# A change to a kernel

A Trainium2 kernel in Tile for eight cores. Each change is traced through the code before it is run; then its result is given, and at the end why.

## The inputs

From the reference program:

~~~python
D_MODEL = 1024
BATCH = 1
SEQ = 512
DEPTH = 1
DA_HEADS = 4
DA_QK_DIM = 64
DA_V_DIM = 2 * DA_QK_DIM
SB_HEADS = 8
SB_DIM = 64
DIL_PAIRS = ((128, 1), (512, 4), (2048, 16))
DIL_GROUPS = len(DIL_PAIRS)
DIL_HEADS_PER_GROUP = 4
DIL_HEADS = DIL_GROUPS * DIL_HEADS_PER_GROUP
DIL_DIM = 128
N_BRANCHES = 3
Q_BLOCK = 128
D_FF = 4 * D_MODEL
PLE_DIM = 256
REL_BUCKETS = 32
REL_MAX_DIST = 2048
BIAS_HEADS = DA_HEADS + DIL_HEADS
DEEPNORM_ALPHA = (2 * DEPTH) ** 0.25
DEEPNORM_BETA = (8 * DEPTH) ** -0.25
LN_EPS = 1e-5
RMS_EPS = 1e-5
IN_SIZES = (
    DA_HEADS * 2 * DA_QK_DIM, DA_HEADS * 2 * DA_QK_DIM, DA_HEADS * DA_V_DIM,
    SB_HEADS * SB_DIM, SB_HEADS * SB_DIM, SB_HEADS * SB_DIM,
    DIL_HEADS * DIL_DIM, DIL_HEADS * DIL_DIM, DIL_HEADS * DIL_DIM,
    N_BRANCHES * D_MODEL,
)
VALUE_SLOTS = (2, 5, 8)
IN_COLS = sum(IN_SIZES)
DA_OUT = DA_HEADS * DA_V_DIM
SB_OUT = SB_HEADS * SB_DIM
DIL_OUT = DIL_HEADS_PER_GROUP * DIL_DIM
def setup_float32(seed: int = 0) -> dict:
    key = jax.random.key(0)
    ks = jax.random.split(key, 20)
    f32 = jnp.float32
    nrm = lambda k, shape, s: jax.random.normal(k, shape, f32) * s
    col_scale = jnp.concatenate([jnp.full((s,), DEEPNORM_BETA if idx in VALUE_SLOTS else 1.0, f32)
                                 for idx, s in enumerate(IN_SIZES)])
    return {
        "x": nrm(ks[0], (BATCH, SEQ, D_MODEL), 1.0),
        "p": nrm(ks[1], (DEPTH, BATCH, SEQ, PLE_DIM), 1.0),
        "w_in": nrm(ks[2], (DEPTH, D_MODEL, IN_COLS), D_MODEL ** -0.5) * col_scale,
        "da_lambda": nrm(ks[3], (DEPTH, 4, DA_QK_DIM), 0.1),
        "da_norm": 1.0 + nrm(ks[4], (DEPTH, DA_V_DIM), 0.02),
        "w_branch_da": nrm(ks[5], (DEPTH, DA_OUT, D_MODEL), DA_OUT ** -0.5),
        "w_branch_sb": nrm(ks[6], (DEPTH, SB_OUT, D_MODEL), SB_OUT ** -0.5),
        "w_branch_dil": nrm(ks[7], (DEPTH, DIL_OUT, D_MODEL), DIL_OUT ** -0.5),
        "w_out": nrm(ks[8], (DEPTH, D_MODEL, D_MODEL), D_MODEL ** -0.5 * DEEPNORM_BETA),
        "ln1_g": 1.0 + nrm(ks[9], (DEPTH, D_MODEL), 0.02),
        "ln1_b": nrm(ks[10], (DEPTH, D_MODEL), 0.02),
        "w_up": nrm(ks[11], (DEPTH, D_MODEL, D_FF), D_MODEL ** -0.5),
        "w_down": nrm(ks[12], (DEPTH, D_FF, D_MODEL), D_FF ** -0.5 * DEEPNORM_BETA),
        "w_ple_gate": nrm(ks[13], (DEPTH, D_MODEL, D_MODEL), D_MODEL ** -0.5),
        "w_ple": nrm(ks[14], (DEPTH, PLE_DIM, D_MODEL), PLE_DIM ** -0.5 * DEEPNORM_BETA),
        "ln2_g": 1.0 + nrm(ks[15], (DEPTH, D_MODEL), 0.02),
        "ln2_b": nrm(ks[16], (DEPTH, D_MODEL), 0.02),
        "rel_bias": nrm(ks[17], (REL_BUCKETS, BIAS_HEADS), 0.3),
    }
def setup_float32(seed=0):
    import zlib
    import numpy as np
    out = dict(_drawn_inputs(seed))
    spreads = {}
    factors = {'da_lambda': 8.0,
     'da_norm': 22.946,
     'ln1_g': 2.783,
     'ln1_b': 2.817,
     'ln2_g': 8.232,
     'ln2_b': 8.189,
     'w_branch_dil': 3.966}
    for name, (base, spread) in spreads.items():
        noise = np.random.default_rng([zlib.crc32(name.encode()), seed]).standard_normal(out[name].shape)
        drawn = base * np.exp(spread * noise) if base else spread * noise
        out[name] = __import__('jax').numpy.asarray(drawn.astype(out[name].dtype))
    for name, factor in factors.items():
        out[name] = (out[name] * factor).astype(out[name].dtype)
    return out
def setup_inputs():
    return {k: jnp.asarray(v).astype(jnp.bfloat16) for k, v in setup_float32(0).items()}
~~~

## The kernel

This version passes the check below. Parts that the changes do not touch are left out, as marked.

~~~python
import math
import ml_dtypes
import numpy as np
import concourse.bass as bass
from concourse import mybir
from concourse.replica_groups import get_cc_xor_peer_info
BF = mybir.dt.bfloat16
F32 = mybir.dt.float32
ACT = mybir.ActivationFunctionType
ALU = mybir.AluOpType
AX = mybir.AxisListType
ALPHA = 2.0 ** 0.25
NEG = -30000.0
LN_EPS = 1e-5
RMS_EPS = 1e-5
LAM_INIT = 0.8 - 0.6 * math.exp(0.0)
def input_shard_spec():
    c8 = ("core_a", "core_b", "hbm")
    return {
        "p": (None, None, c8, None),
        "w_up": (None, None, c8),
        "w_down": (None, c8, None),
    }
def _bucket(d):
    d = np.maximum(d, 0)
    lr = np.log(np.maximum(d, 1).astype(np.float32) / np.float32(16)) / np.float32(math.log(2048 / 16))
    large = 16 + (lr.astype(np.float32) * np.float32(16)).astype(np.int32)
    return np.where(d < 16, d, np.minimum(large, 31))
def _onehot(dist, valid):
    n = len(dist)
    oh = np.zeros((33, n), np.float32)
    b = np.where(valid, _bucket(dist), 32)
    oh[b, np.arange(n)] = 1.0
    return oh
def _consts():
# ... lines 36 to 39 left out
    mask = np.where(i[:, None] >= i[None, :], NEG, 0.0)
    c = np.concatenate([eye, flip, neg_l, mask], axis=1).astype(ml_dtypes.bfloat16)
    pair = np.where((i[:, None] % 32) == (i[None, :] % 32), 1.0 / 1024, 0.0).astype(np.float32)
    z = np.arange(770)
    d = 511 - z
    oh_da = _onehot(d, d >= 0)
    oh_g0 = _onehot(d, (d >= 0) & (d <= 128))
    oh_nat = np.stack([oh_da, oh_g0], axis=1).astype(ml_dtypes.bfloat16)
    z = np.arange(384)
    s = 255 - z
    oh_g1 = _onehot(2 * s, (s >= 0) & (s % 2 == 0))
    oh_g2 = _onehot(2 * s, (s >= 0) & (s % 8 == 0))
    oh_own = np.concatenate([oh_g1, oh_g2], axis=1).astype(ml_dtypes.bfloat16)
    return c, pair, oh_nat, oh_own
def kernel(tc, ins, outs):
# ... lines 55 to 64 left out
    with (
# ... lines 66 to 68 left out
        tc.psum_pool(name="ps1", bufs=2) as ps1,
        tc.psum_pool(name="ps2", bufs=1) as ps2,
        tc.tile_pool(name="dr", bufs=1, space=bass.MemoryType.DRAM) as dr,
    ):
        def bank(name, shape=(128, 512), dt=F32):
            return ps.tile(list(shape), dt, name=name, tag="pj")
        def small(name, shape=(128, 512), dt=F32):
            return ps1.tile(list(shape), dt, name=name, tag="sm")
        def wide(name):
            return ps2.tile([128, 512], F32, name=name + "a", tag="za"), ps2.tile([128, 1024], F32, name=name + "b", tag="zb")
        x_sb = sb.tile([128, 4, 1024], BF, name="x_sb", tag="B")
        cst = sb.tile([128, 8 * 128], BF, name="cst")
        eye, flip, neg_l, maskn, neg_1, meanm, eye_ah, eye_al = (cst[:, k * 128:(k + 1) * 128] for k in range(8))
        oho = sb.tile([33, 768], BF, name="oho")
        ohn = sb.tile([33, 2, 768], BF, name="ohn", tag="I")
        rbf = sb.tile([33, 16], BF, name="rbf")
        rb4 = sb.tile([33, 4, 4], BF, name="rb4")
        w_sb = sb.tile([128, 8, 3, 64], BF, name="w_sb", tag="H")
# ... lines 87 to 100 left out
        w_da = sb.tile([128, 2, 8, 128], BF, name="w_da", tag="D")
        w_dl = sb.tile([128, 4, 8, 128], BF, name="w_dl", tag="A")
# ... lines 103 to 116 left out
        w_gt = sb.tile([128, 8, 384], BF, name="w_gt", tag="E")
        sp.dma_start(out=w_gt[:], in_=wv[:, :, bass.ds(pid * 384 + 7680, 384)])
        sp.dma_start(out=w_da[:, 0], in_=wv[:, :, bass.ds(head * 128, 128)])
        w_x = [sb.tile([128, 2, 8, 128], BF, name=f"w_x{j}") for j in range(2)]
        wcv = w_in[0].rearrange("(k p) (c n) -> p c k n", p=128, n=512)
        def load_dl(s, g):
            sp.dma_start(out=w_dl[:, s * g], in_=wv[:, :, bass.ds(head * 128 + (3072 + s * 1536 + g * 512), 128)])
        epsc = sb.tile([128, 2], F32, name="epsc")
        pool_e.memset(epsc[:, 0:1], RMS_EPS)
        pool_e.memset(epsc[:, 1:2], LN_EPS)
        sel = sb.tile([2, 2], F32, name="sel")
        sel_d = nc.inline_tensor(np.array([[-1.0, 0.0], [0.0, 1.0]], np.float32), name="c_sel")
        sp.dma_start(out=sel[:], in_=sel_d[:, :])
        onef = sb.tile([1, 1], F32, name="onef")
        pool_e.memset(onef[:], 1.0)
        sb_src = sb.tile([128, 8, 64], BF, name="sb_src")
        sb_rec = sb.tile([128, 8, 64], BF, name="sb_rec")
        da_src = sb.tile([128, 8, 32], BF, name="da_src")
        da_rec = sb.tile([128, 8, 32], BF, name="da_rec")
        dl_src = sb.tile([128, 8, 32], BF, name="dl_src")
        dl_rec = sb.tile([128, 8, 32], BF, name="dl_rec")
        kvx = sb.tile([128, 2, 2, 512], BF, name="kvx")
        g_src = sb.tile([128, 8, 3, 64], BF, name="g_src")
        g_rec = sb.tile([128, 8, 3, 64], BF, name="g_rec")
        x1_src = sb.tile([128, 8, 64], BF, name="x1_src")
        y_all = sb.tile([128, 2, 8, 4, 64], BF, name="y_all")
        st_src = sb.tile([2, 64], BF, name="st_src")
        st_all = sb.tile([128, 8, 64], BF, name="st_all")
        pool_e.memset(st_all[:], 0.0)
        ln1z = sb.tile([128, 8, 128], BF, name="ln1z")
        pool_e.memset(ln1z[:], 0.0)
        c_rec = sb.tile([128, 2, 8, 256], BF, name="c_rec")
        o_src = sb.tile([128, 2, 256], BF, name="o_src")
        o_all = sb.tile([128, 2, 8, 256], BF, name="o_all")
        with tc.collective(
            replica_groups=groups,
            shared_outs=[kvx[:], w_x[0][:], w_x[1][:], sb_rec[:], da_rec[:], dl_rec[:], g_rec[:], y_all[:], st_all[0:2], c_rec[:], o_all[:]],
            sems=16,
        ) as cc:
            def a2a(k, dst, src, pat):
                inc = cc.remote_dma_broadcast_einops(dst, src, remote_sem=cc.sems[k], rearrange=pat)
                cc.wait_inc(cc.sems[k], inc, acquire=[dst])
            def ag(k, dst, src, pat):
                inc = cc.remote_dma_broadcast_einops(dst, src, remote_sem=cc.sems[k], repeat=pat)
                cc.wait_inc(cc.sems[k], inc, acquire=[dst])
            def proj(dst, w, rhs):
                for k in range(8):
                    pe.matmul(dst, lhsT=w[:, k], rhs=rhs[:, k, :], start=(k == 0), stop=(k == 7))
            def projv(dst, xs, lo, w):
                for k in range(8):
                    pe.matmul(dst, lhsT=xs[:, k, lo:lo + 128], rhs=w[:, k, :], start=(k == 0), stop=(k == 7))
            with tc.manual_schedule():
                wz = sb.tile([128, 512], BF, name="wz", tag="F2")
# ... lines 170 to 173 left out
                xT = sb.tile([128, 8, 512], BF, name="xT", tag="C")
                xw = sb.tile([128, 8, 256], BF, name="xw", tag="G")
                for t in range(4):
# ... lines 177 to 179 left out
                    dve.tensor_copy(xT[:, 0:4, t * 128:(t + 1) * 128], tp[:, 0:4, :])
                    act.copy(xT[:, 4:8, t * 128:(t + 1) * 128], tp[:, 4:8, :])
                    pool_e.tensor_copy(xw[:, :, t * 64:(t + 1) * 64], xT[:, :, bass.ds(ppar + t * 128, 64, step=2)])
                for n, w_ in enumerate((w_da[:, 1], w_dl[:, 3])):
                    b_ = bank(f"kv{n}")
                    proj(b_[:], w_, xT)
                    (dve.tensor_copy, act.copy)[n](kvx[:, 0, n], b_[:])
                for arm in tc.SwitchCoreId([mybir.EngineType.Pool]):
                    peer = get_cc_xor_peer_info(arm.logical, 1, node_id_4=arm.node_id_4)
                    cc.remote_dma(kvx[:, 1], kvx[:, 0], remote_sem=cc.sems[14], pid=peer.peer_pid, routing_id=peer.peer_routing_id, dma_engine_mask=peer.peer_dma_mask)
                    cc.wait_inc(cc.sems[14], bin(peer.peer_dma_mask).count("1"), acquire=[kvx[:, 1]])
                ln_s = sb.tile([4, 768], BF, name="ln_s", tag="F")
# ... lines 192 to 199 left out
                ln_d = dr.tile([4, 768], BF, name="ln_d")
# ... lines 201 to 205 left out
                tda = sb.tile([128, 512], BF, name="tda", tag="TD")
                tdl = sb.tile([128, 896], BF, name="tdl")
                sq = sb.tile([64, 512], BF, name="sq")
                sk = sb.tile([64, 512], BF, name="sk")
                sv = sb.tile([128, 4, 64], BF, name="sv")
# ... lines 211 to 226 left out
                w_o = sb.tile([128, 8, 1024], BF, name="w_o")
                wov = ins["w_out"][0].rearrange("(k p) n -> p k n", p=128)
                w_u = sb.tile([128, 8, 512], BF, name="w_u", tag="B")
                def load_br(b, nm):
                    t_ = w_br[b] = sb.tile([128, 4, 1024], BF, name=nm)
                    for k in range(4):
                        sp.dma_start(out=t_[:, k], in_=ins[nm][0].rearrange("(k p) n -> p k n", p=128)[:, k])
                load_br(0, "w_branch_sb")
                lam_t = sb.tile([128, 4, 64], BF, name="lam_t")
                sp.dma_start(out=lam_t[:].rearrange("p a b -> p (a b)"), in_=ins["da_lambda"][0:1].rearrange("o a b -> o (a b)").to_broadcast([128, 256]))
                ng_t = sb.tile([128, 1], BF, name="ng_t")
                with nc.allow_non_contiguous_dma(reason="tiny"):
                    sp.dma_start(out=ng_t[:], in_=ins["da_norm"][0:1, :].rearrange("o f -> f o"))
                p_t = sb.tile([64, 256], BF, name="p_t")
                sp.dma_start(out=p_t[:], in_=ins["p"][0, 0])
                ln1r = sb.tile([16, 128], BF, name="ln1r", tag="Z")
# ... lines 243 to 250 left out
                def gate(j):
                    gp = bank(f"gp{j}")
                    proj(gp[:], w_gt[:, :, j * 128:(j + 1) * 128], xT)
                    return gp
                def gate_act(j, gp):
                    ge = wk.tile([128, 512], F32, name="ge", tag="f32w")
                    act.activation(ge[:], gp[:], ACT.Exp, scale=-1.0)
                    act.activation(ge[:], ge[:], ACT.Ln, bias=1.0)
                    act.activation(g_src[:, :, j, :], ge[:].rearrange("p (s f) -> p s f", s=8), ACT.Exp, scale=-1.0)
                gate_act(0, gate(0))
                za, zb = wide("z")
                zoff = {0: 0, 1: 512, 3: 896, 2: 1024}
                def zslice(o_, n):
                    return za[:, o_:o_ + n] if o_ < 512 else zb[:, o_ - 512:o_ - 512 + n]
                for i in (0, 1, 3, 2):
                    o_, w_ = zoff[i], 512 - 128 * i
                    pe.matmul(zslice(o_, w_), lhsT=sk[:, i * 128:(i + 1) * 128], rhs=sq[:, i * 128:], start=(i != 3), stop=False, skip_group_check=True)
                    pe.matmul(zslice(o_, 128), lhsT=eye, rhs=maskn, start=False, stop=False, skip_group_check=True)
                zm = sb.tile([128, 1280], F32, name="zm", tag="J")
                spb = sb.tile([128, 1280], BF, name="spb")
                parts = (slice(0, 512), slice(512, 1280))
                zp = (za[:, :], zb[:, 0:768])
                for sl, z_ in zip(parts, zp):
                    dve.tensor_scalar_min(zm[:, sl], z_, 30.0)
# ... lines 275 to 280 left out
                for i in range(4):
                    for j in range(i, 4):
                        w_ = 512 - 128 * j
                        o_ = zoff[i] + (j - i) * 128
                        pe.matmul(zslice(o_, w_), lhsT=(neg_l if j == i else neg_1), rhs=spb[:, zoff[j]:zoff[j] + w_], start=False, stop=True, skip_group_check=True)
                aT = sb.tile([128, 1280], BF, name="aT")
                for sl, z_ in zip(parts, zp):
                    act.activation(aT[:, sl], z_, ACT.Exp)
                gate_act(2, gp2)
                dq = sb.tile([128, 256], BF, name="dq")
                dk = sb.tile([128, 2, 512], BF, name="dk")
                dv = sb.tile([128, 4, 128], BF, name="dv")
                lk0 = sb.tile([128, 512], BF, name="lk0")
                lv0 = sb.tile([128, 4, 128], BF, name="lv0")
                vt = sb.tile([128, 2, 512], BF, name="vt", tag="F2")
                xo = sb.tile([128, 8, 64], BF, name="xo")
# ... lines 297 to 317 left out
                for n, dst in enumerate((dv, lv0)):
                    vtp = bank(f"vtp{n}", (128, 4, 128), BF)
                    for t in range(4):
                        pe.transpose(vtp[:, t, :], vt[:, n, t * 128:(t + 1) * 128], eye)
                    (dve.tensor_copy, act.copy)[n](dst[:], vtp[:])
                so = small("so", (128, 4, 64))
                for t in range(4):
# ... lines 325 to 327 left out
                so2 = sb.tile([128, 4, 2, 64], BF, name="so2")
                dve.tensor_copy(so2[:, :, 0, :], so[:])
                act.copy(so2[:, :, 1, :], so[:])
                da_a, da_b = wide("das")
                dview = {(0, 0): (0, 256), (0, 1): (256, 256), (1, 0): (512, 512), (1, 1): (1024, 512)}
                dsl = {}
                for (qt, m), (o_, w_) in dview.items():
                    d_ = dsl[qt, m] = da_a[:, o_:o_ + w_] if qt == 0 else da_b[:, o_ - 512:o_ - 512 + w_]
                    pe.matmul(d_, lhsT=dq[:, qt * 128:(qt + 1) * 128], rhs=dk[:, m, :w_], start=True, stop=True)
                dmx = sb.tile([128, 4], F32, name="dmx")
                dsum = sb.tile([128, 4], F32, name="dsum")
                dpr = sb.tile([128, 1536], BF, name="dpr", tag="J2")
# ... lines 340 to 343 left out
                lq = sb.tile([128, 3, 256], BF, name="lq")
                lk = sb.tile([128, 2, 256], BF, name="lk")
                lv = sb.tile([128, 2, 2, 128], BF, name="lv")
                LS = 128 ** -0.5
                tdl0 = sb.tile([128, 512], BF, name="tdl0", tag="TD")
# ... lines 349 to 360 left out
                lm = sb.tile([128, 2, 64], F32, name="lm")
# ... lines 362 to 367 left out
                ln1 = sb.tile([128, 2, 8], BF, name="ln1")
# ... lines 369 to 371 left out
                ln1f = sb.tile([128, 8], F32, name="ln1f")
# ... lines 373 to 375 left out
                g1x = sb.tile([128, 2, 8, 64], BF, name="g1x", tag="I")
# ... lines 377 to 381 left out
                pT = sb.tile([128, 2, 64], BF, name="pT")
                dve.tensor_copy(pT[:], pT_p[:])
                ls_a, ls_b = wide("dls")
                lsx = (ls_a[:, 0:512], ls_b[:, 0:896])
                segs = [
# ... lines 387 to 397 left out
                lmx = sb.tile([128, 2], F32, name="lmx")
                lsum = sb.tile([128, 2], F32, name="lsum")
                lpr = sb.tile([128, 1408], BF, name="lpr", tag="J")
                dpt = sb.tile([128, 12, 128], BF, name="dpt", tag="PT")
                def dapt(n0, nb):
                    tps = small(f"dpt{n0}", (128, nb, 128), BF)
                    for n in range(nb):
                        pe.transpose(tps[:, n, :], dpr[:, (n0 + n) * 128:(n0 + n + 1) * 128], eye)
                    return tps
                lspan = ((0, 512), (512, 1408))
                def dil_max(qt):
                    dve.tensor_tensor_reduce(lsx[qt], lsx[qt], (tdl0[:], tdl[:])[qt], -1.0, 3.0e38, ALU.add, ALU.min, lmx[:, qt:qt + 1])
                def dil_exp(qt):
                    a, b = lspan[qt]
                    act.activation(lpr[:, a:b], lsx[qt], ACT.Exp, scale=-1.0, bias=lmx[:, qt:qt + 1], accum_out=lsum[:, qt:qt + 1])
                lms = sb.tile([128, 2], F32, name="lms")
                rl = sb.tile([128, 2], F32, name="rl")
                t0_, t1_ = dapt(0, 4), dapt(4, 8)
                dil_max(0)
                dil_exp(0)
                dil_max(1)
                act.copy(dpt[:, 0:4], t0_[:])
                dve.tensor_copy(dpt[:, 4:8], t1_[:, 0:4])
                dve.tensor_copy(dpt[:, 8:12], t1_[:, 4:8])
                dve.reduce_sum(lms[:], lm[:], axis=AX.X)
                dil_exp(1)
                act.activation(lms[:], lms[:], ACT.Exp)
                b_ = bank("lv12", (128, 2, 2, 128))
                for g in range(2):
                    for t in range(2):
                        projv(b_[:, g, t, :], xw, t * 128, w_x[g][:, 1])
                nlam = sb.tile([128, 1], F32, name="nlam")
                dve.tensor_tensor(nlam[:], lms[:, 1:2], lms[:, 0:1], ALU.subtract)
                dve.tensor_scalar_add(nlam[:], nlam[:], -LAM_INIT)
                ng = sb.tile([128, 1], F32, name="ng")
                dve.tensor_scalar_mul(ng[:], ng_t[:], 1.0 - LAM_INIT)
                r_ = sb.tile([128, 4], F32, name="r_")
                dve.reciprocal(r_[:], dsum[:])
                dve.tensor_scalar(r_[:, 1:4:2], r_[:, 1:4:2], nlam[:], None, ALU.mult)
                act.copy(lv[:], b_[:])
                dop = small("dop", (128, 2, 2, 128))
                for qt in range(2):
                    for m in range(2):
                        nb = 2 * (qt + 1)
                        n0 = (4 if qt else 0) + m * nb
                        for n in range(nb):
                            pe.matmul(dop[:, qt, m, :], lhsT=dpt[:, n0 + n, :], rhs=dv[:, n, :], start=(n == 0), stop=(n == nb - 1))
                t1 = sb.tile([128, 2, 128], F32, name="t1")
                of = sb.tile([128, 2, 128], F32, name="of")
                ss = sb.tile([128, 2], F32, name="ss")
                ob = sb.tile([128, 2, 128], BF, name="ob")
                def da_mix(qt):
                    dve.tensor_scalar(t1[:, qt], dop[:, qt, 1], r_[:, 2 * qt + 1:2 * qt + 2], None, ALU.mult)
                    dve.scalar_tensor_tensor(of[:, qt], dop[:, qt, 0], r_[:, 2 * qt:2 * qt + 1], t1[:, qt], ALU.mult, ALU.add)
                def da_sq(qt):
                    act.activation(t1[:, qt], of[:, qt], ACT.Square, accum_out=ss[:, qt:qt + 1])
                lpt = sb.tile([128, 11, 128], BF, name="lpt", tag="J2")
                def dilpt(n0, nb, pool):
                    tps = pool(f"lpt{n0}", (128, nb, 128), BF)
                    for n in range(nb):
                        pe.transpose(tps[:, n, :], lpr[:, (n0 + n) * 128:(n0 + n + 1) * 128], eye)
                    return tps
                tp0, tp4, tp8 = dilpt(0, 4, small), dilpt(4, 4, bank), dilpt(8, 3, bank)
                act.copy(lpt[:, 0:4], tp0[:])
                da_mix(0)
                dve.tensor_copy(lpt[:, 4:8], tp4[:])
                act.copy(lpt[:, 8:11], tp8[:])
                dve.reciprocal(rl[:], lsum[:])
                da_sq(0)
                uv_p, _ = wide("uv")
                def uvmm(ks):
                    for k in ks:
                        pe.matmul(uv_p[:], lhsT=ln1z[:, k], rhs=w_u[:, k, :], start=(k == 0), stop=(k == 7))
                da_mix(1)
                da_sq(1)
                uvmm(range(0, 2))
                act.activation(ss[:], ss[:], ACT.Ln, bias=epsc[:, 0:1], scale=1.0 / 128)
                act.activation(ss[:], ss[:], ACT.Exp, scale=-0.5)
                sbm = sb.tile([128, 4, 64], BF, name="sbm")
                rv = sb_rec[:].rearrange("p (k two) f -> p k two f", two=2)
                pool_e.tensor_copy(sbm[0:64], rv[0:64, :, 0, :])
                pool_e.tensor_copy(sbm[64:128], rv[64:128, :, 1, :])
                dar = da_rec[:].rearrange("p (h two) v -> p h v two", two=2)
                dlr = dl_rec[:].rearrange("p (h two) v -> p h v two", two=2)
                gv = g_rec[:].rearrange("p r j f -> p (r j) f")
                def bmm(b, eps, rhs_, js):
                    for j in js:
                        for k in range(4):
                            pe.matmul(eps[j // 4][:, j % 4, :], lhsT=w_br[b][:, k, j * 128:(j + 1) * 128], rhs=rhs_[:, k], start=(k == 0), stop=(k == 3))
                def branch(b, rhs_, js=range(8)):
                    if b == 0:
                        e_ = bank("ep0", (128, 8, 64))
                        eps = (e_[:, 0:4], e_[:, 4:8])
                    else:
                        eps = (bank(f"ep{b}a", (128, 4, 64))[:], small(f"ep{b}b", (128, 4, 64))[:])
                    mg = sb.tile([128, 8, 64], BF, name=f"mg{b}")
                    bmm(b, eps, rhs_, js)
                    return eps, mg, (1, 0, 2)[b] * 8
                def merge(eps, mg, gb, prev=None):
                    for hf in range(2):
                        hs = slice(hf * 4, hf * 4 + 4)
                        dve.tensor_tensor(mg[:, hs], eps[hf], gv[:, gb + hf * 4:gb + hf * 4 + 4], ALU.mult)
                        if prev is not None:
                            dve.tensor_tensor(mg[:, hs], mg[:, hs], prev[:, hs], ALU.add)
                    return mg
                def wout(mg, jh, kh):
                    for k in range(kh * 4, kh * 4 + 4):
                        for j in range(jh * 4, jh * 4 + 4):
                            pe.matmul(mps[jh][:, j % 4, :], lhsT=w_o[:, k, j * 128:(j + 1) * 128], rhs=mg[:, k, :], start=False, stop=k == 7, skip_group_check=True)
                vs = [lv0[:, 0], lv0[:, 1], lv[:, 0, 0], lv[:, 1, 0],
                      lv0[:, 1], lv0[:, 2], lv0[:, 3], lv[:, 0, 0], lv[:, 0, 1], lv[:, 1, 0], lv[:, 1, 1]]
                lo_ = small("lo", (128, 2, 128))
                for qt, (n0, nb) in enumerate(((0, 4), (4, 7))):
                    for n in range(nb):
                        pe.matmul(lo_[:, qt, :], lhsT=lpt[:, n0 + n, :], rhs=vs[n0 + n], start=(n == 0), stop=(n == nb - 1))
                obl = sb.tile([128, 2, 128], BF, name="obl")
                br0 = branch(0, sbm[:], range(4))
                for qt in range(2):
                    dve.tensor_scalar(obl[:, qt], lo_[:, qt], rl[:, qt:qt + 1], None, ALU.mult)
                pool_e.tensor_copy(w_o[0:1, 4:5, 0:1], obl[0:1, 1:2, 0:1].rearrange("p o f -> p f o"))
                for k in range(4, 5):
                    sp.dma_start(out=w_o[:, k], in_=wov[:, k])
                for qt in range(2):
                    act.mul(ob[:, qt], of[:, qt], ss[:, qt:qt + 1])
                ot = small("lot", (128, 256))
                for qt in range(2):
                    pe.matmul(ot[:, qt * 128:(qt + 1) * 128], lhsT=obl[:, qt], rhs=flip, start=True, stop=True)
                dve.tensor_copy(dl_src[:].rearrange("p a b -> p (a b)"), ot[:])
                a2a(2, dl_rec[:], dl_src[:], "R p S f -> S p R f")
                bmm(0, br0[0], sbm[:], range(4, 8))
                pool_e.tensor_copy(w_o[0:1, 5:8, 0:1], dl_src[0:1, 5:8, 0:1])
                for k in range(5, 8):
                    sp.dma_start(out=w_o[:, k], in_=wov[:, k])
                w_pl = sb.tile([128, 2, 1024], BF, name="w_pl")
                pool_e.tensor_copy(w_pl[0:1, 0:2, 0:1], dl_src[0:1, 0:2, 0:1])
                for k in range(2):
                    sp.dma_start(out=w_pl[:, k], in_=ins["w_ple"][0].rearrange("(k p) n -> p k n", p=128)[:, k])
                ot = small("dot", (128, 256))
                for qt in range(2):
                    pe.matmul(ot[:, qt * 128:(qt + 1) * 128], lhsT=ob[:, qt], rhs=flip, start=True, stop=True)
                act.mul(da_src[:].rearrange("p a b -> p (a b)"), ot[:], ng[:])
                uvmm(range(2, 5))
                a2a(1, da_rec[:], da_src[:], "R p S f -> S p R f")
                mg0 = merge(*br0)
                ln2 = sb.tile([128, 2, 256], BF, name="ln2")
                for qc in range(4):
                    for q, nm in enumerate(("ln2_g", "ln2_b")):
                        sp.dma_start(out=ln2[qc * 32:(qc + 1) * 32, q, :], in_=ins[nm][0:1, qc * 256:(qc + 1) * 256].to_broadcast([32, 256]))
                pair = sb.tile([128, 128], F32, name="pair")
                sp.dma_start(out=pair[:], in_=pair_d[:, :])
                w_us = sb.tile([128, 8, 512], BF, name="w_us", tag="C")
                for k in range(4):
                    act.mul(w_us[:, k], w_u[:, k], ln1f[:, k:k + 1])
                for k in range(4, 8):
                    dve.tensor_scalar(w_us[:, k], w_u[:, k], ln1f[:, k:k + 1], None, ALU.mult)
                def pquarter(dst, lhs, rhs, n, t, ks=None):
                    for k in ks or range(n):
                        for qc in range(4):
                            pe.matmul(dst[qc * 32:(qc + 1) * 32, t * 256:(t + 1) * 256], lhsT=lhs[:, k, t * 32:(t + 1) * 32], rhs=rhs[k][:, qc * 256:(qc + 1) * 256],
                                      start=(k == 0 and t == 0), stop=(k == n - 1), skip_group_check=True)
                br2 = branch(2, dlr)
                mg2 = merge(*br2, mg0)
                mg1 = merge(*branch(1, dar), mg2)
                mps = [bank(f"mp{h}", (128, 4, 64))[:] for h in range(2)]
                for k in range(8):
                    for e in (eye_ah, eye_al):
                        pe.matmul(mps[k // 4][:, k % 4, :], lhsT=e, rhs=xo[:, k, :], start=(k % 4 == 0 and e is eye_ah), stop=False, skip_group_check=True)
                uvmm(range(5, 8))
                uv = sb.tile([128, 512], BF, name="uv")
                act.copy(uv[:], uv_p[:])
                wout(mg1, 0, 0)
                wout(mg1, 0, 1)
                wout(mg1, 1, 0)
                wout(mg1, 1, 1)
                pw = sb.tile([128, 512], BF, name="pw", tag="H")
                y3 = sb.tile([128, 3, 8, 64], BF, name="y3", tag="F2")
                y1, dd, dsq = (y3[:, q] for q in range(3))
                dve.tensor_copy(y1[:, 0:4], mps[0])
                act.copy(y1[:, 4:8], mps[1])
                for hf in range(2):
                    hs = slice(hf * 4, hf * 4 + 4)
                    ag(4 + hf, y_all[:, hf].rearrange("p r k f -> p r (k f)"), y1[:, hs].rearrange("p k f -> p (k f)"), "R p f -> S p R f")
                oza, ozb = wide("oz")
                mu_p = oza[:, 0:64]
                va_p = ozb[:, 0:64]
                for k in range(8):
                    pe.matmul(mu_p, lhsT=meanm, rhs=y1[:, k, :], start=(k == 0), stop=(k == 7))
                for hf in range(2):
                    hs = slice(hf * 4, hf * 4 + 4)
                    dve.tensor_tensor(dd[:, hs], y1[:, hs], mu_p.unsqueeze(1).to_broadcast([128, 4, 64]), ALU.subtract)
                    if hf == 0:
                        act.activation(dsq[:, hs], dd[:, hs], ACT.Square)
                    else:
                        dve.tensor_tensor(dsq[:, hs], dd[:, hs], dd[:, hs], ALU.mult)
                pw_p = small("pw_p")
                pquarter(pw_p, pT, [w_pl[:, 0], w_pl[:, 1]], 2, 0)
                pquarter(pw_p, pT, [w_pl[:, 0], w_pl[:, 1]], 2, 1)
                for k in range(8):
                    pe.matmul(va_p, lhsT=meanm, rhs=dsq[:, k, :], start=(k == 0), stop=(k == 7))
                lnv = sb.tile([128, 64], F32, name="lnv", tag="Z")
                act.activation(lnv[:], va_p, ACT.Ln, bias=epsc[:, 1:2])
                sg2 = sb.tile([2, 64], F32, name="sg2")
                act.activation(sg2[:], lnv[0:2], ACT.Exp, scale=0.5)
                rsb = sb.tile([128, 64], BF, name="rsb")
                act.activation(rsb[:], lnv[:], ACT.Exp, scale=-0.5)
                rs2 = sb.tile([1, 64], F32, name="rs2")
                act.activation(rs2[:], lnv[0:1], ACT.Exp)
                dve.tensor_scalar(sg2[:], sg2[:], sel[:, 1:2], None, ALU.mult)
                dve.scalar_tensor_tensor(st_src[:], mu_p[0:2], sel[:, 0:1], sg2[:], ALU.mult, ALU.add)
                ag(6, st_all[0:2], st_src[:], "R p f -> S p R f")
                act.copy(pw[:], pw_p[:])
                for hf in range(2):
                    hs = slice(hf * 4, hf * 4 + 4)
                    dve.tensor_tensor(dd[:, hs], dd[:, hs], g1x[:, 0, hs], ALU.mult)
                    dve.tensor_tensor(dd[:, hs], dd[:, hs], rsb[:].unsqueeze(1).to_broadcast([128, 4, 64]), ALU.mult)
                    dve.tensor_tensor(x1_src[:, hs], dd[:, hs], g1x[:, 1, hs], ALU.add)
                w_pga = sb.tile([128, 4, 1024], BF, name="w_pga", tag="A")
                w_pgs = [w_pga[:]] + [w_[:].rearrange("p a k n -> p a (k n)") for w_ in w_x]
                w_pg = [w_[:, k] for w_ in w_pgs for k in range(w_.shape[1])]
                for w_ in w_pgs:
                    pool_e.tensor_copy(w_[0:1, :, 0:1], st_all[0:1, 0:w_.shape[1], 0:1])
                wpgv = ins["w_ple_gate"][0].rearrange("(k p) n -> p k n", p=128)
                w_d = sb.tile([128, 4, 1024], BF, name="w_d")
                pool_e.tensor_copy(w_d[0:1, :, 0:1], st_all[0:1, 0:4, 0:1])
                for k in range(4):
                    sp.dma_start(out=w_d[:, k], in_=ins["w_down"][0].rearrange("(k p) n -> p k n", p=128)[:, k])
                for k in range(8):
                    sp.dma_start(out=w_pg[k], in_=wpgv[:, k])
                hid = sb.tile([128, 4, 512], BF, name="hid", tag="D")
                hps = {}
                def up_half(j, hf):
                    if hf == 0:
                        hps[j] = bank(f"hp{j}", (128, 4, 8, 16))
                    for k in range(hf * 4, hf * 4 + 4):
                        pe.matmul(hps[j][:], lhsT=w_us[:, k, j * 128:(j + 1) * 128],
                                  rhs=y_all[:, k // 4, :, k % 4, :].rearrange("p r (b i) -> p b r i", b=4), start=(k == 0), stop=False)
                def up_end(j):
                    hp = hps[j]
                    pe.matmul(hp[:], lhsT=uv[:, j * 128:(j + 1) * 128], rhs=st_all[:].rearrange("p r (b i) -> p b r i", b=4), start=False, stop=True)
                    hpf = hp[:].rearrange("p b r i -> p (b r i)")
                    for hf in range(1 if j < 3 else 2):
                        cs = slice(0, 512) if j < 3 else slice(hf * 256, hf * 256 + 256)
                        hr = wk.tile([128, 512], BF, name="hr", tag="bfw")
                        act.activation(hr[:, cs], hpf[:, cs], ACT.Relu)
                        dve.tensor_tensor(hid[:, j, cs], hr[:, cs], hr[:, cs], ALU.mult)
                for j in range(2):
                    up_half(j, 0)
                for j in range(2):
                    up_half(j, 1)
                    up_end(j)
                for j in range(2, 4):
                    up_half(j, 0)
                    up_half(j, 1)
                    up_end(j)
                c_all = sb.tile([128, 8, 2, 256], BF, name="c_all", tag="B")
                y2 = sb.tile([128, 2, 256], F32, name="y2", tag="G")
                mv = sb.tile([128, 2, 2], F32, name="mv")
                sgf = sb.tile([128, 2, 256], F32, name="sgf", tag="E")
                sgb = sb.tile([128, 2, 256], BF, name="sgb")
                base = sb.tile([128, 2, 256], F32, name="base", tag="PT")
                rq_p = ozb[:, 512:514]
                for t in range(2):
                    for qc in range(4):
                        pe.matmul(rq_p[qc * 32:(qc + 1) * 32, t:t + 1], lhsT=rs2[:, t * 32:(t + 1) * 32], rhs=onef[:], start=True, stop=True, skip_group_check=True)
                rq = sb.tile([128, 2], F32, name="rq")
                dve.tensor_copy(rq[:], rq_p)
                epq = sb.tile([128, 2], F32, name="epq")
                dve.scalar_tensor_tensor(epq[:], rq[:], LN_EPS, rq[:], ALU.mult, ALU.mult)
                arq = sb.tile([128, 2], F32, name="arq")
                dve.tensor_scalar(arq[:], rq[:], ALPHA, None, ALU.mult)
                cpa, cpb = wide("cp")
                cps = (cpa[:, 0:256], cpb[:, 0:256])
                pp = small("pp")
                bp = small("bp")
                abp = wk.tile([128, 512], F32, name="abp", tag="f32w")
                def resid():
                    for t in range(2):
                        for k in range(8):
                            qc, kk = k // 2, k % 2
                            pe.matmul(bp[qc * 32:(qc + 1) * 32, t * 256 + kk * 128:t * 256 + (kk + 1) * 128], lhsT=x1_src[:, k, t * 32:(t + 1) * 32], rhs=eye, start=True, stop=True, skip_group_check=True)
                    for t in range(2):
                        act.mul(abp[:, t * 256:(t + 1) * 256], bp[:, t * 256:(t + 1) * 256], arq[:, t:t + 1])
                def ple_mm(t, ks=None):
                    pquarter(pp, x1_src, w_pg, 8, t, ks)
                def ple(t):
                    ts_ = slice(t * 256, (t + 1) * 256)
                    sg = sgf[:, t]
                    act.activation(sg, pp[:, ts_], ACT.Exp, scale=-1.0)
                    act.activation(sg, sg, ACT.Ln, bias=1.0)
                    act.activation(sgb[:, t], sg, ACT.Exp, scale=-1.0)
                    ple_base(t)
                def ple_base(t):
                    ts_ = slice(t * 256, (t + 1) * 256)
                    dve.tensor_tensor(sgb[:, t], sgb[:, t], pw[:, ts_], ALU.mult)
                    dve.scalar_tensor_tensor(base[:, t], sgb[:, t], rq[:, t:t + 1], abp[:, ts_], ALU.mult, ALU.add)
                got = [0, 0]
                def down(t, qc, mid=None):
                    fp = bank(f"fp{t}{qc}", (128, 2, 256))
                    for b, k in (((0, 0), (1, 0), (0, 1), (1, 1), (0, 2), (1, 2), (0, 3), (1, 3)) if t == qc == 0 else [(b, k) for b in range(2) for k in range(4)]):
                            if mid is not None and (b, k) == (1, 0):
                                mid()
                            bb = t * 2 + b
                            first = b == 0 and k == 0 if t == qc == 0 else k == 0
                            pe.matmul(fp[:, b, :], lhsT=hid[:, k, bb * 128:(bb + 1) * 128], rhs=w_d[:, k, qc * 256:(qc + 1) * 256], start=first, stop=(k == 3), skip_group_check=True)
                    n = t * 4 + qc
                    src = c_all[:, n]
                    if n == 7:
                        act.copy(src, fp[:])
                    elif n % 2 == 0:
                        act.copy(src, fp[:])
                    else:
                        dve.tensor_copy(src, fp[:])
                    inc = cc.remote_dma_broadcast_einops(c_rec[qc * 32:(qc + 1) * 32, t], src, remote_sem=cc.sems[7 + t], rearrange="R (S i) b f -> S (b i) R f")
                    got[t] += inc
                    if qc == 3:
                        cc.wait_inc(cc.sems[7 + t], got[t], acquire=[c_rec[:, t]])
                vv = sb.tile([128, 2], F32, name="vv")
                mean = sb.tile([128, 2], F32, name="mean")
                def reduce_half(t):
                    cq = cps[t]
                    for r in range(8):
                        pe.matmul(cq, lhsT=eye, rhs=c_rec[:, t, r, :], start=(r == 0), stop=(r == 7))
                    dve.scalar_tensor_tensor(y2[:, t], cq, 1.0, base[:, t], ALU.mult, ALU.add, accum_out=mv[:, t, 0:1])
                    act.activation(sgf[:, t], y2[:, t], ACT.Square, accum_out=mv[:, t, 1:2])
                def norm_mm(t):
                    pe.matmul(cpb[:, 512 + 4 * t:514 + 4 * t], lhsT=pair[:], rhs=mv[:, t], start=True, stop=True)
                def norm_var(t):
                    st = cpb[:, 512 + 4 * t:514 + 4 * t]
                    dve.tensor_copy(mean[:, t:t + 1], st[:, 0:1])
                    dve.scalar_tensor_tensor(vv[:, t:t + 1], mean[:, t:t + 1], mean[:, t:t + 1], st[:, 1:2], ALU.mult, ALU.subtract, reverse1=True)
                def norm_sub(t):
                    dve.scalar_tensor_tensor(y2[:, t], y2[:, t], mean[:, t:t + 1], ln2[:, 0], ALU.subtract, ALU.mult)
                def norm_ln(t):
                    act.activation(vv[:, t:t + 1], vv[:, t:t + 1], ACT.Ln, bias=epq[:, t:t + 1])
                def norm_exp(t):
                    act.activation(vv[:, t:t + 1], vv[:, t:t + 1], ACT.Exp, scale=-0.5)
                def norm_out(t):
                    dve.scalar_tensor_tensor(o_src[:, t], y2[:, t], vv[:, t:t + 1], ln2[:, 1], ALU.mult, ALU.add)
                def send_half(t):
                    if t == 0:
                        ag(9, o_all[:, 0], o_src[:, 0], "R p f -> S p R f")
                    else:
                        for h in range(4):
                            ag(10 + h, o_all[h * 32:(h + 1) * 32, 1], o_src[h * 32:(h + 1) * 32, 1], "R p f -> S p R f")
                def store_half(t):
                    ov = out[0].rearrange("(r t2 tok) (q c) -> t2 q tok r c", r=8, t2=2, q=4)
                    for qc in range(4):
                        (sp if qc % 2 == 0 or t == 0 else act).dma_start(out=ov[t, qc], in_=o_all[qc * 32:(qc + 1) * 32, t])
                for qc in range(4):
                    down(0, qc)
                resid()
                ple_mm(0)
                ple(0)
                down(1, 0)
                def mid():
                    ple_mm(1, range(0, 3))
                    norm_mm(0)
                    norm_var(0)
                    norm_ln(0)
                    norm_exp(0)
                    norm_sub(0)
                    norm_out(0)
                down(1, 1, lambda: reduce_half(0))
                down(1, 2, mid)
                down(1, 3)
                send_half(0)
                store_half(0)
                ple_mm(1, range(3, 8))
                sg = sgf[:, 1]
                act.activation(sg, pp[:, 256:512], ACT.Exp, scale=-1.0)
                act.activation(sg, sg, ACT.Ln, bias=1.0)
                act.activation(sgb[:, 1], sg, ACT.Exp, scale=-1.0)
                ple_base(1)
                reduce_half(1)
                norm_mm(1)
                norm_var(1)
                norm_ln(1)
                norm_exp(1)
                norm_sub(1)
                norm_out(1)
                send_half(1)
                store_half(1)
~~~

## The check

Each version is built for the chip and then run in the instruction-level simulator with its race detector on. The run must end, and the outputs must be finite and agree with the reference within bounds. A version can fail by a data race, a semaphore race, a deadlock, NaN or inf, wrong values, a read of memory that it has not written, or a refusal by the build. The simulator fills memory that was never written with NaN and refuses most reads of bytes that still belong to an earlier tile. Tile gives a tile its slot at its first write; tiles of one tag take their slots in the order in which the code first writes them, while other ready work may be reordered; a deadlock over slots is found when the kernel is built.

## Change 1, to the kernel above

~~~diff
--- before.py
+++ after.py
@@ -562,9 +562,6 @@
                 for k in range(8):
                     for e in (eye_ah, eye_al):
                         pe.matmul(mps[k // 4][:, k % 4, :], lhsT=e, rhs=xo[:, k, :], start=(k % 4 == 0 and e is eye_ah), stop=False, skip_group_check=True)
-                uvmm(range(5, 8))
-                uv = sb.tile([128, 512], BF, name="uv")
-                act.copy(uv[:], uv_p[:])
                 wout(mg1, 0, 0)
                 wout(mg1, 0, 1)
                 wout(mg1, 1, 0)
@@ -577,8 +574,8 @@
                 for hf in range(2):
                     hs = slice(hf * 4, hf * 4 + 4)
                     ag(4 + hf, y_all[:, hf].rearrange("p r k f -> p r (k f)"), y1[:, hs].rearrange("p k f -> p (k f)"), "R p f -> S p R f")
-                oza, ozb = wide("oz")
-                mu_p = oza[:, 0:64]
+                ozb = ps2.tile([128, 1024], F32, name="ozb", tag="zb")
+                mu_p = ozb[:, 576:640]
                 va_p = ozb[:, 0:64]
                 for k in range(8):
                     pe.matmul(mu_p, lhsT=meanm, rhs=y1[:, k, :], start=(k == 0), stop=(k == 7))
@@ -589,6 +586,7 @@
                         act.activation(dsq[:, hs], dd[:, hs], ACT.Square)
                     else:
                         dve.tensor_tensor(dsq[:, hs], dd[:, hs], dd[:, hs], ALU.mult)
+                uvmm(range(5, 8))
                 pw_p = small("pw_p")
                 pquarter(pw_p, pT, [w_pl[:, 0], w_pl[:, 1]], 2, 0)
                 pquarter(pw_p, pT, [w_pl[:, 0], w_pl[:, 1]], 2, 1)
@@ -605,6 +603,8 @@
                 dve.tensor_scalar(sg2[:], sg2[:], sel[:, 1:2], None, ALU.mult)
                 dve.scalar_tensor_tensor(st_src[:], mu_p[0:2], sel[:, 0:1], sg2[:], ALU.mult, ALU.add)
                 ag(6, st_all[0:2], st_src[:], "R p f -> S p R f")
+                uv = sb.tile([128, 512], BF, name="uv")
+                act.copy(uv[:], uv_p[:])
                 act.copy(pw[:], pw_p[:])
                 for hf in range(2):
                     hs = slice(hf * 4, hf * 4 + 4)
@@ -701,9 +701,7 @@
                             pe.matmul(fp[:, b, :], lhsT=hid[:, k, bb * 128:(bb + 1) * 128], rhs=w_d[:, k, qc * 256:(qc + 1) * 256], start=first, stop=(k == 3), skip_group_check=True)
                     n = t * 4 + qc
                     src = c_all[:, n]
-                    if n == 7:
-                        act.copy(src, fp[:])
-                    elif n % 2 == 0:
+                    if n > 3 or n % 2 == 0:
                         act.copy(src, fp[:])
                     else:
                         dve.tensor_copy(src, fp[:])
@@ -713,9 +711,13 @@
                         cc.wait_inc(cc.sems[7 + t], got[t], acquire=[c_rec[:, t]])
                 vv = sb.tile([128, 2], F32, name="vv")
                 mean = sb.tile([128, 2], F32, name="mean")
+                csum = sb.tile([128, 256], F32, name="csum", tag="TD")
+                def reduce_dve(h):
+                    fs = slice(h * 128, (h + 1) * 128)
+                    dve.reduce_sum(csum[:, fs], c_rec[:, 0, :, fs].rearrange("p r f -> p f r"), axis=AX.X)
                 def reduce_half(t):
-                    cq = cps[t]
-                    for r in range(8):
+                    cq = cps[t] if t else csum[:]
+                    for r in range(8) if t else ():
                         pe.matmul(cq, lhsT=eye, rhs=c_rec[:, t, r, :], start=(r == 0), stop=(r == 7))
                     dve.scalar_tensor_tensor(y2[:, t], cq, 1.0, base[:, t], ALU.mult, ALU.add, accum_out=mv[:, t, 0:1])
                     act.activation(sgf[:, t], y2[:, t], ACT.Square, accum_out=mv[:, t, 1:2])
@@ -747,6 +749,7 @@
                     down(0, qc)
                 resid()
                 ple_mm(0)
+                reduce_dve(0)
                 ple(0)
                 down(1, 0)
                 def mid():
@@ -757,7 +760,9 @@
                     norm_exp(0)
                     norm_sub(0)
                     norm_out(0)
-                down(1, 1, lambda: reduce_half(0))
+                down(1, 1)
+                reduce_dve(1)
+                reduce_half(0)
                 down(1, 2, mid)
                 down(1, 3)
                 send_half(0)
~~~

### Trace

1. Hunks in order.
 - H1: removes `uvmm(range(5, 8))`, the `uv` tile and `act.copy(uv[:], uv_p[:])` from before `wout`.
 - H2: `wide("oz")` becomes one tile `ozb`, tag `zb`, [128, 1024] F32; `mu_p` becomes `ozb[:, 576:640]`.
 - H3: `uvmm(range(5, 8))` reappears after the `dsq` loop and before `pw_p`.
 - H4: `uv` and its copy reappear after `ag(6, ...)`.
 - H5: in `down`, copies of n = 4..7 all go to ACT; n = 1, 3 stay on DVE.
 - H6: new `csum` [128, 256] F32, tag `TD`; new `reduce_dve(h)`; `reduce_half(0)` takes `csum` instead of eight PE matmuls into `cpa`.
 - H7: `reduce_dve(0)` after `ple_mm(0)`.
 - H8: `down(1, 1)` loses its callback; `reduce_dve(1)` and `reduce_half(0)` follow it.

2. H1, H3: the accumulation group of `uv_p`. Its matmuls run k = 0, 1 after `da_sq`, k = 2, 3, 4 after the `da_src` scaling, and now k = 5, 6, 7 after `dsq`, with `start=(k == 0)` and `stop=(k == 7)`. Could another start clear its bits in the longer window? By the Trainium skill's PSUM page a first matmul clears only its own 2 KiB bank on the quadrants written. `uv_p` is [128, 512] F32, exactly one bank, tag `za`, bufs 1. The groups now inside the window are `mps` (tag `pj`) and `mu_p` (tag `zb`), so none touches it.

3. Who could take the `za` slot before `act.copy(uv[:], uv_p[:])`? The old `oza` was the next `za` tile, first written by the mean matmuls. Had it remained, those matmuls would have waited for a copy placed later. H2 removes it. The next `za` tile is `cpa`, and after H6 `cps[0]` is never selected: `cq = cps[t] if t else csum[:]`. So `cpa` is never written, needs no slot, and nothing waits on `uv_p`.

4. Inputs of the moved matmuls: `ln1z[:, k]` and `w_u[:, k, :]`. `w_u` has tag `B`; the next printed `B` tile is `c_all`, first written by `act.copy(src, fp[:])` in `down(0, 0)`. PE issues k = 5..7 long before the matmuls of `fp00`, so the release of `w_u` does not wait on anything after `c_all`. `ln1z` has its own tag. Clean.

5. H4: `uv` is read only by `up_end`: `lhsT=uv[:, j * 128:(j + 1) * 128]`. The first `up_end(0)` comes after the copy in program order. ACT's preceding instructions are `rsb` and `rs2`, which need `va_p`; its PE group is issued after `uvmm(range(5, 8))`. The next, `act.copy(pw[:], pw_p[:])`, also depends on earlier PE work. No loop between PE and ACT arises.

6. H2: banks of `ozb`. 1024 F32 are 4096 bytes, two banks: columns 0..511 and 512..1023. `va_p` is 0:64, bank 0. `mu_p` is 576:640, bytes 2304..2559, bank 1, within one bank. `rq_p = ozb[:, 512:514]` is also bank 1, columns disjoint from `mu_p`.

7. Does the start of `rq_p` spoil `mu_p`? The start clears bits, not data, and the `mu_p` group closed at k = 7. Its last reader is `dve.scalar_tensor_tensor(st_src[:], mu_p[0:2], ...)`, earlier in the code than the `rq_p` matmuls. A collision of PE write and DVE read in bank 1 remains to be asked. Both are accesses of one tile, and Tile orders same-bank pairs of two engines within a tensor, so PE waits for `st_src`. `st_src` needs `sg2` from ACT, itself after `va_p`; nothing there waits on `rq_p`. No cycle.

8. While PE writes `va_p` in bank 0, DVE may read `mu_p` in bank 1. Different banks do not collide. The subtraction still has only one PSUM input, `mu_p`, beside SBUF `y1`; `st_src` likewise has only `mu_p` in PSUM. Legal.

9. Slots of `zb`: `ls_b`, then the unwritten second tile of `wide("uv")`, then `ozb`, then `cpb`. The first write of `cpb` is now `norm_mm(0)` into columns 512:514. Last reader of `ozb` is `dve.tensor_copy(rq[:], rq_p)`, issued before every `down`. That slot frees without help from later work.

10. H5: `c_all[:, n]` is a separate region per n, so no reuse arises. For n = 5 the ACT copy follows `fp11` matmuls and precedes the `Square` of `reduce_half(0)`. ACT thus makes that copy before it waits on the reduction. For n = 6 the ACT copy comes after `norm_ln(0)` and `norm_exp(0)`; those need only local PE and DVE results and t = 0 data.

11. H6: space of `csum`. 256 × 4 = 1024 bytes per partition; `tda` and `tdl0` are 512 × 2 = 1024 bytes. The slot does not grow. The last printed reader of `tdl0` is `dil_max(0)`, far before `reduce_dve(0)`, so the slot is free.

12. The reduction shape. `c_rec[:, 0, :, fs]` is [128, 8, 128] with steps 256 and 1; rearranged to p f r it is [128, 128, 8], innermost step 256 elements. Axis X leaves [128, 128], the shape of `csum[:, fs]`. The partition stays dim 0, which the skill's SBUF page requires. h = 0 covers 0:128 and h = 1 covers 128:256. VectorE reduces along the free dimension in fp32 and the output is F32, so no low-precision sum occurs. The value is the sum over r = 0..7, what the identity matmuls produced.

13. Is `c_rec[:, 0]` landed when DVE reads it? In `down(0, 3)`: `cc.wait_inc(cc.sems[7 + t], got[t], acquire=[c_rec[:, t]])` with all four increments summed, before `reduce_dve(0)` in the code. The acquire covers all of `c_rec[:, 0]`, so both reads depend on it. Peer data for t = 1 lands in `c_rec[:, 1]` under `sems[8]`, disjoint bytes.

14. Can DVE waiting in `reduce_dve(0)` starve a peer? The DVE copies of n = 1 and 3 precede it on the queue, so every core's t = 0 sends are out first. After it stands `ple_base(0)`, whose consumer is `reduce_half(0)`. The t = 1 copies run on ACT alone (step 10). No cross-core cycle.

15. H8: `reduce_half(0)` reads `csum[:]` after both halves are written; this same-engine dependence is tracked by Tile. Its other input, `base[:, 0]`, is written by `ple_base(0)` earlier. Both inputs are F32 in SBUF and start at partition 0, so no quadrant mismatch arises. `norm_mm(0)` reads `mv[:, 0]` inside `down(1, 2)` at (b, k) = (1, 0), after both accumulator outputs were issued.

16. `mid` starts `norm_mm(0)` in `cpb` bank 1; `reduce_half(1)` later uses `cpb[:, 0:256]` in bank 0; `norm_mm(1)` starts again in bank 1 at 516:518 and clears only bits. The data of 512:514 were already consumed by `norm_var(0)`.

17. Weighing: no step led to a failure. The riskiest new access is the DVE read of `c_rec[:, 0]`, closed by the `wait_inc` with `acquire=[c_rec[:, t]]`; next is the long-lived `uv_p`, closed by the removal of `oza` and the never-written `cpa`. The forecast is that the version passes.

Verdict before the run: it passes the check (chance of passing: 88 in 100).

### Result

The version passed the check.

## Why change 1 passed

A near version deadlocked:

~~~text
concourse.bass_interp.DeadlockException: Deadlock detected!
Tile oza_3549 (needed by I-3551, InstMatmult from kernel.py::581) is waiting for a slot of tag 'za' of pool 'ps2' (bufs=1); all of that tag's slots are held by uva_3271.
If the tiles on a line above must be live at the same time, raise bufs= for their tag or give some of them another tag.
Core 0, ins I-3552, InstMatmult from kernel.py::581 deadlocked waiting for instruction I-3551, InstMatmult from kernel.py::581 to start in instruction I-3552
Core 0, ins I-3553, InstMatmult from kernel.py::581 deadlocked waiting for instruction I-3552, InstMatmult from kernel.py::581 to start in instruction I-3553
[cut]
~~~

From that version to this one:

~~~diff
--- before.py
+++ after.py
@@ -575,6 +575,6 @@
                     hs = slice(hf * 4, hf * 4 + 4)
                     ag(4 + hf, y_all[:, hf].rearrange("p r k f -> p r (k f)"), y1[:, hs].rearrange("p k f -> p (k f)"), "R p f -> S p R f")
-                oza, ozb = wide("oz")
-                mu_p = oza[:, 0:64]
+                ozb = ps2.tile([128, 1024], F32, name="ozb", tag="zb")
+                mu_p = ozb[:, 576:640]
                 va_p = ozb[:, 0:64]
                 for k in range(8):
~~~

The change stretches the life of `uv_p`. Its group now ends with `uvmm(range(5, 8))` after the `dsq` loop, and `act.copy(uv[:], uv_p[:])` comes later still. `uv_p` holds the only `za` slot (`ps2`, `bufs=1`) until that copy. The mean matmuls are issued in between and feed `dd`, `dsq`, `va_p` and `st_src`.

The line that keeps this right is `ozb = ps2.tile([128, 1024], F32, name="ozb", tag="zb")` with `mu_p = ozb[:, 576:640]`: the mean matmuls need no `za` slot. The columns lie inside the second bank of `ozb`, apart from `va_p` in the first.

The near version kept `oza, ozb = wide("oz")` and `mu_p = oza[:, 0:64]`. Its message says `oza` is waiting for a `za` slot and that all are held by `uva`. Those mean matmuls stand ahead of `uvmm(range(5, 8))` on the PE queue, so the matmuls that would complete `uv_p`, and the copy that would release it, cannot be reached. That there is one slot and `uv_p` holds it comes from the pool's `bufs=1` and the message; that it stays held until the last accessor is how Tile releases a tile, since the release depends on all of the tile's accessors.

The later `za` tile, `cpa`, is never written, because `reduce_half(0)` uses `csum`.

On a chip. No chip run of this version is shown, and a pass in the simulator leaves that open.

The trace in hindsight. The forecast was right, and step 3 decided it: it named the wait of `oza` on a copy placed later and the hunk that removes it. Step 9 is false in "the first write of `cpb` is now `norm_mm(0)`" only if an earlier write existed; `cps[1]` is first written by `reduce_half(1)`, after `mid`, so it stands. Recounts hold: `mu_p` spans bytes 2304 to 2559, `csum` 1024 bytes. The pass settles, for the simulator, the doubts over the `zb` banks, the strided reduction and the order of `c_rec` reads. Step 13 fits the settled rule that `acquire=` makes later reads of the buffer wait for the count. Step 11 spoke of printed readers of `tdl0` only; some lines there are left out.

To carry over. When part of an accumulation group and its evacuation are moved later, list every tile of the same PSUM tag first written between the old and new places; with `bufs=1`, one such tile, issued on PE ahead of the group's end where `tc.manual_schedule()` fixes PE's order, deadlocks the build.
